# A change to a kernel

A Trainium2 kernel in raw Bass. Each change is traced through the code before it is run; then its result is given, and at the end why.

## The inputs

From the reference program:

~~~python
D_MODEL = 1024
BATCH = 1
SEQ = 256
DEPTH = 2
GRID_W = 64
CTX_LEN = 256
N_MIXERS = 4
Q_BLOCK = 128
CHUNK = 64
ROPE_THETA = 10000.0
NORM_EPS = 1e-6
N_MOD = 9
D_FF = 2816
DIFF_HEADS = 8
DIFF_HEAD_DIM = D_MODEL // DIFF_HEADS // 2
RET_HEADS = 4
RET_KEY_DIM = D_MODEL // RET_HEADS
RET_VAL_DIM = 2 * D_MODEL // RET_HEADS
HGRN_EXPAND = 128
HGRN_HEADS = D_MODEL // HGRN_EXPAND
HGRN_KEY_DIM = HGRN_EXPAND
HGRN_VAL_DIM = D_MODEL // HGRN_HEADS
GQA_HEAD_DIM = 128
GQA_Q_HEADS = D_MODEL // GQA_HEAD_DIM
GQA_KV_HEADS = 2
GQA_GROUP = GQA_Q_HEADS // GQA_KV_HEADS
kernel_name = "hybrid_interleaved_diffusion_trunk"
_drawn_inputs = setup_inputs
def setup_inputs(seed: int = 0) -> dict:
    key = jax.random.key(seed)
    ks = jax.random.split(key, 32)
    D, F = D_MODEL, D_FF
    cnt = [len(range(m, DEPTH, N_MIXERS)) for m in range(N_MIXERS)]
    nA, nB, nC, nD = cnt
    def nrm(i, shape, scale):
        return jax.random.normal(ks[i], shape, jnp.float32) * scale
    gqa_in = D + 2 * GQA_KV_HEADS * GQA_HEAD_DIM
    return {
        "x": nrm(0, (BATCH, SEQ, D), 1.0),
        "c": nrm(1, (BATCH, D), 1.0),
        "ctx": nrm(2, (BATCH, CTX_LEN, D), 1.0),
        "c_ctx": nrm(3, (D,), 1.0),
        "mod_w": nrm(4, (DEPTH, D, N_MOD * D), 0.5 * D ** -0.5),
        "mod_b": nrm(5, (DEPTH, N_MOD * D), 0.02),
        "ffn1_w13": nrm(6, (DEPTH, D, 2 * F), D ** -0.5),
        "ffn1_w2": nrm(7, (DEPTH, F, D), F ** -0.5),
        "ffn2_w13": nrm(8, (DEPTH, D, 2 * F), D ** -0.5),
        "ffn2_w2": nrm(9, (DEPTH, F, D), F ** -0.5),
        "diff_w_in": nrm(10, (nA, D, 3 * D), D ** -0.5),
        "diff_w_out": nrm(11, (nA, D, D), D ** -0.5),
        "diff_lambda": nrm(12, (nA, 4, DIFF_HEAD_DIM), 0.1),
        "diff_subln_g": 1.0 + nrm(13, (nA, 2 * DIFF_HEAD_DIM), 0.02),
        "ret_w_in": nrm(14, (nB, D, 6 * D), D ** -0.5),
        "ret_w_out": nrm(15, (nB, 2 * D, D), (2 * D) ** -0.5),
        "ret_decay_exp": 5.0 + jnp.arange(RET_HEADS, dtype=jnp.float32) + nrm(16, (nB, 2, RET_HEADS), 0.1),
        "hgrn_w_in": nrm(17, (nC, D, 5 * D), D ** -0.5),
        "hgrn_w_out": nrm(18, (nC, D, D), D ** -0.5),
        "hgrn_lb_logits": nrm(19, (DEPTH, D), 0.1),
        "hgrn_norm_g": 1.0 + nrm(20, (nC, HGRN_VAL_DIM), 0.02),
        "gqa_w_in": nrm(21, (nD, D, gqa_in), D ** -0.5),
        "gqa_w_out": nrm(22, (nD, D, D), D ** -0.5),
        "gqa_q_norm_g": 1.0 + nrm(23, (nD, GQA_HEAD_DIM), 0.02),
        "gqa_k_norm_g": 1.0 + nrm(24, (nD, GQA_HEAD_DIM), 0.02),
        "final_norm_g": 1.0 + nrm(25, (D,), 0.02),
    }
def setup_inputs(seed=0):
    import zlib
    import numpy as np
    out = dict(_drawn_inputs(seed))
    spreads = {}
    factors = {'diff_lambda': 3.766, 'diff_subln_g': 8.0, 'final_norm_g': 2.808}
    for name, (base, spread) in spreads.items():
        noise = np.random.default_rng([zlib.crc32(name.encode()), seed]).standard_normal(out[name].shape)
        drawn = base * np.exp(spread * noise) if base else spread * noise
        out[name] = __import__('jax').numpy.asarray(drawn.astype(out[name].dtype))
    for name, factor in factors.items():
        out[name] = (out[name] * factor).astype(out[name].dtype)
    return out
~~~

## The kernel

This version passes the check below. Parts that the changes do not touch are left out, as marked.

~~~python
from contextlib import ExitStack
import concourse.bass as bass
from concourse import mybir
import numpy as np
ALU = mybir.AluOpType
ACT = mybir.ActivationFunctionType
AX = mybir.AxisListType
F32 = mybir.dt.float32
F32R = mybir.dt.float32r
P = 128
D = 1024
DT = D // P
LAT = 256
CTX = 256
TOK = LAT + CTX
# ... lines 16 to 25 left out
CW = 256
W2_ROWS = (6, 5, 6, 5)
UP_PAIRS = F // CW
# ... lines 29 to 32 left out
AT_VALUES, AT_SUM, AT_SPREAD = 6, 9, 11
AT_SQUARE, AT_HI = 7, 12
V_STEPS = 4 * (DH - 1) + AT_HI + 1
RH = 4
RK = 256
# ... lines 38 to 44 stand in the diff
def rope_rows(n_tokens, head_dim):
    nq = head_dim // 4
    t = np.arange(n_tokens, dtype=np.float32)
    row, col = np.floor(t / GRID_W).astype(np.float32), np.mod(t, GRID_W).astype(np.float32)
    inv = np.float32(THETA) ** (-np.arange(nq, dtype=np.float32) * np.float32(2.0) / np.float32(head_dim // 2))
# ... lines 50 to 70 left out
def plan():
    phases = []
    at = dict(q=0, s=0, n=0, x=0, u=0, xh=0, unit=START_UNITS)
    def add(kind, q=0, s=0, n=0, x=0, u=0, **kw):
        phases.append(dict(kind=kind, **at, **kw))
        at["unit"] += kw.get("units", 0)
# ... lines 77 to 108 left out
def trunk(nc, x, c, ctx_in, c_ctx, mod_w, mod_b, f1_w13, f1_w2, f2_w13, f2_w2, diff_w_in, diff_w_out,
          diff_lambda, diff_subln_g, ret_w_in, ret_w_out, ret_decay_exp, final_norm_g, consts, out):
    phases = plan()
    pairs_total = phases[-1]["q"]
    with ExitStack() as stack:
        def sb(name, shape, dt=F32, where=stack):
            return where.enter_context(nc.sbuf_tensor(name, shape, dt))
        def sem(name):
            return stack.enter_context(nc.semaphore(name))
# ... lines 118 to 120 left out
        raw = sb("raw", [P, 2, 8, CW])
        wh = sb("wh", [P, 2, 8, CW], F32R)
        wl = sb("wl", [P, 2, 8, CW], F32R)
        tmp = sb("tmp", [P, 5, TOK])
# ... lines 125 to 128 left out
        cond = sb("cond", [P, DT, 2])
# ... lines 130 to 135 left out
        acc = tmp[:, 4, :].rearrange("p (j c) -> p j c", j=2)
        modw = sb("modw", [P, 2 * DT * P])
        modw_slot = modw[:].rearrange("p (s k c) -> p s k c", s=2, k=DT // 2)
# ... lines 139 to 165 left out
        stage = [part(DT, CW) for _ in range(START_UNITS)]
# ... lines 167 to 194 left out
        pt = stack.enter_context(nc.psum_tensor("pt", [P, 8, TOK], F32))
        SUM, BC = 7, 6
        raw_landed = [sem("raw_landed0"), sem("raw_landed1")]
        hi_ready = sem("hi_ready")
        lo_ready = sem("lo_ready")
        chunk_done = sem("chunk_done")
        first_tile_done = sem("first_tile_done")
        evac = [sem("evac0"), sem("evac1")]
        u_hi_done, u_ready = sem("u_hi_done"), sem("u_ready")
        x_ready = sem("x_ready")
        x_hi_done = sem("x_hi_done")
        normed, affine = sem("normed"), sem("affine")
        sq_ready, sq_added = sem("sq_ready"), sem("sq_added")
        sum_ready, var_ready, rstd_ready = sem("sum_ready"), sem("var_ready"), sem("rstd_ready")
        bcast_ready = sem("bcast_ready")
# ... lines 210 to 215 stand in the diff
        ones_ready, turned, unturned = sem("ones_ready"), sem("turned"), sem("unturned")
        cond_ready, h_loaded = sem("cond_ready"), sem("h_loaded")
        lam_step, lam_exp = sem("lam_step"), sem("lam_exp")
        rope_landed, swapped, rope_terms, roped = (sem("rope_landed"), sem("swapped"), sem("rope_terms"),
                                                   sem("roped"))
        scored, topped, shifted, exped = sem("scored"), sem("topped"), sem("shifted"), sem("exped")
        share_step, mixed, probs_turned, probs_ready = (sem("share_step"), sem("mixed"), sem("probs_turned"),
                                                        sem("probs_ready"))
        pv_done, o_copied, o_squared, o_summed = sem("pv_done"), sem("o_copied"), sem("o_squared"), sem("o_summed")
        hvar_ready, hrstd_ready, hbcast_ready = sem("hvar_ready"), sem("hrstd_ready"), sem("hbcast_ready")
        o_scaled, o_hi = sem("o_scaled"), sem("o_hi")
        g_step, g_act, expo_ready = sem("g_step"), sem("g_act"), sem("expo_ready")
        dec_sum, dec_exp, dec_done = sem("dec_sum"), sem("dec_exp"), sem("dec_done")
        rscored, rprobs, rpv, rcopied, rsquared, rsummed = (sem("rscored"), sem("rprobs"), sem("rpv"),
                                                            sem("rcopied"), sem("rsquared"), sem("rsummed"))
        rvar, rrstd, rdiag, rbcast, rscaled = sem("rvar"), sem("rrstd"), sem("rdiag"), sem("rbcast"), sem("rscaled")
        gated, gate_hi = sem("gated"), sem("gate_hi")
        y_done, y_turned, y_copied, stored = sem("y_done"), sem("y_turned"), sem("y_copied"), sem("stored")
# ... lines 234 to 249 stand in the diff
            def load(n, slot, pair, src, rows=8, first=False):
                if not first:
                    sp.wait_ge(lo_ready, n - 1)
                sp.dma_start(raw[:, slot, 0:rows, :], src).then_inc(raw_landed[slot], 16)
            def column(v, j):
                return v[:, :, j, :] if isinstance(j, int) else v[:, :, bass.ds(j, 1), :].rearrange("p k j c -> p k (j c)")
            sp.dma_start(keep[:], consts[:, 0:C_KEEP]).then_inc(keep_landed, 16)
            for k, src in enumerate((c, c_ctx.rearrange("(a n) -> a n", a=1), final_norm_g.rearrange("(a n) -> a n", a=1))):
# ... lines 258 to 266 left out
            for g in range(START_UNITS):
                sp.dma_start(stage[g], unit_v[0][:, :, g, :]).then_inc(stage_landed[g], 16)
            for ph in phases:
                kind, q0 = ph["kind"], ph["q"]
                if kind == "up":
                    v = w13[ph["f"]][ph["L"]].rearrange("(k p) (a j c) -> a p k j c", p=P, a=2, c=CW)
                    def pair(i, first=False):
                        for s in range(2):
                            load(2 * (q0 + i) + s, s, q0 + i, column(v[s], i), first=first)
                    if q0 == 0:
                        pair(0, first=True)
                    with sp.Fori(0 if q0 else 1, UP_PAIRS) as i:
                        pair(i)
                elif kind == "down":
                    v = (w2[ph["f"]][ph["L"]] if ph["f"] else (diff_w_out if ph["L"] == 0 else ret_w_out)[0]).rearrange(
                        "(k p) (j c) -> p k j c", p=P, c=CW)
                    nc_ = len(ph["rows"])
# ... lines 284 to 290 left out
                elif kind in ("diff_qk", "diff_v", "ret_q", "ret_k", "ret_v", "ret_gate"):
                    w, col0, count = {"diff_qk": (diff_w_in, 0, 4), "diff_v": (diff_w_in, 2 * D, 2),
# ... lines 293 to 310 left out
        def _(pool):
            nc.gpsimd.memset(ones[:], 1.0).then_inc(ones_ready, 1)
            nc.gpsimd.memset(nhalf, -0.5).then_inc(ones_ready, 1)
            def clear(n, units=0):
                if n:
                    pool.wait_ge(sum_ready, n)
                    pool.wait_ge(unit_summed, units)
                nc.gpsimd.memset(ssq, 0.0).then_inc(sq_added, 1)
            def add(n, e, T):
                pool.wait_ge(sq_ready, DT * n + e + 1)
                pool.wait_ge(sq_added, (1 + POOLED) * n + e + 1)
                nc.gpsimd.tensor_tensor(ssq[:, 0:T], ssq[:, 0:T], tmp[:, e % 2, 0:T], ALU.add).then_inc(sq_added, 1)
# ... lines 323 to 325 left out
            for ph in phases:
                kind = ph["kind"]
                if kind in ("norm", "final"):
# ... lines 329 to 333 left out
                if kind == "norm":
                    T = ph["T"]
                    for k in range(DT):
                        pool.wait_ge(affine, ph["xh"] + T // LAT * (k + 1))
                        pool.wait_ge(x_hi_done, ph["xh"] + T // LAT * (k + 1))
                        nc.gpsimd.tensor_tensor(xl[:, k, 0:T], tmp[:, 2 + k % 2, 0:T], xh[:, k, 0:T].bitcast(F32),
                                                ALU.subtract).then_inc(x_ready, 1)
                if ph.get("units"):
# ... lines 342 to 348 stand in the diff
                        pool.dma_start(modw_slot[:, e], src).then_inc(mod_landed[e], 16)
                    if kind == "up" and ph["L"] == 0 and ph["f"] == 2:
                        pool.wait_ge(probs_turned, V)
                    for e in range(2):
                        fetch(u0, e, u0 // (MODT // 2))
                    for L in range(DEPTH):
                        a = max(u0 + 1, L * MODT // 2)
                        b = min(u0 + ph["units"], (L + 1) * MODT // 2)
                        if a < b:
                            with pool.Fori(a, b) as u:
                                for e in range(2):
                                    fetch(u, e, L)
                if kind == "down":
                    n, T = ph["n"], ph["T"]
                    clear(n, ph["unit"])
                    for e in range(POOLED):
                        add(n, e, T)
                elif kind == "diff_attn":
                    for h in range(DH):
# ... lines 368 to 371 left out
                        nc.gpsimd.tensor_tensor(xl[:, h, :], tmp[:, 2 + h % 2, :], xh[:, h, :].bitcast(F32),
                                                ALU.subtract).then_inc(x_ready, 1)
                elif kind == "ret_attn":
                    pool.wait_ge(rvar, 1)
                    nc.gpsimd.tensor_tensor(hrstd[:, 0:2 * RH], hvar[:, 0:2 * RH], nhalf.to_broadcast([P, 2 * RH]),
# ... lines 377 to 387 stand in the diff
                else:
                    act.wait_ge(chunk_done, n + 1)
            def square(n, e, slot, d, T):
                nc.scalar.activation(tmp[:, slot, 0:T], row(hT, d)[:, 0:T], ACT.Square).then_inc(sq_ready, 1)
            act.wait_ge(turned, 1)
            nc.scalar.activation(cond[:, :, 0], pt[:, 4, 0:DT], ACT.Silu).then_inc(cond_ready, 1)
            nc.scalar.activation(cond[:, :, 1], pt[:, 4, DT:2 * DT], ACT.Silu).then_inc(cond_ready, 1)
            nc.scalar.copy(gcols[:], pt[:, 4, 2 * DT:3 * DT + 1]).then_inc(cond_ready, 1)
            for d in range(DT):
                act.wait_ge(h_loaded, d + 1)
# ... lines 398 to 403 stand in the diff
                kind, q0, s0, T = ph["kind"], ph["q"], ph["s"], ph.get("T")
                if kind == "norm":
                    n, x0, m0 = ph["n"], ph["x"], ph["L"] * MODT + 3 * ph["sub"] * DT
                    act.wait_ge(cols_ready, 2 * n + 1)
                    act.wait_ge(unit_ready, units_of(ph["L"], 3 * ph["sub"] + 1))
                    for k in range(DT):
                        act.wait_ge(normed, DT * n + k + 1)
                        for b in range(T // LAT):
                            nc.scalar.activation(xh[:, k, b * LAT:(b + 1) * LAT], tmp[:, k % 2, b * LAT:(b + 1) * LAT],
                                                 ACT.Identity, bias=modT[:, m0 + k, b:b + 1],
                                                 scale=sc1[:, k, b:b + 1]).then_inc(x_hi_done, 1)
                elif kind == "up":
                    def pair(i):
                        for t in range(2):
                            tile_done(s0 + i, 0, t, 2 * (q0 + i))
                            nc.scalar.activation(tmp[:, t, 0:T], pt[:, t, 0:T], ACT.Silu).then_inc(evac[0], 1)
                        split(q0 + i + 1, 0)
                        for t in range(2):
                            act.wait_ge(evac[1], 2 * (s0 + i) + t + 1)
                            nc.scalar.copy(row(uh, 2 * i + t)[:, 0:T], tmp[:, 2 + t, 0:T]).then_inc(u_hi_done, 1)
                        split(q0 + i + 1, 1)
                    pair(0)
                    with act.Fori(1, UP_PAIRS) as i:
                        pair(i)
                elif kind == "down":
                    nc_, n = len(ph["rows"]), ph["n"]
                    def two_tiles(i):
                        for g in range(2):
                            for e in range(nc_):
                                c_ = g * nc_ + e
                                chunk = 2 * q0 + 2 * nc_ * i + c_
                                if e == nc_ - 1:
                                    for t in range(2):
                                        act.wait_ge(evac[g], 2 * (s0 + i) + t + 1)
# ... lines 438 to 452 stand in the diff
                        for s in range(2):
                            for t in range(2):
                                tile_done(s0 + i, s, t, 2 * (q0 + i) + s)
                                nc.scalar.copy(row(dst, 4 * i + 2 * s + t)[:, 0:T], pt[:, 2 * s + t, 0:T]).then_inc(evac[s], 1)
                            split(q0 + i + 1, s)
                elif kind in ("diff_v", "ret_v"):
                    dst, count = (vd, 2) if kind == "diff_v" else (vr, 4)
                    with act.Fori(0, count) as i:
                        for s in range(2):
                            for b in range(2):
                                tile_done(s0 + i, s, b, 2 * (q0 + i) + s)
                                nc.scalar.copy(dst[:, 2 * b:2 * b + 2, bass.ds((2 * i + s) * CW, CW)],
                                               pt[:, 2 * s + b, :].rearrange("p (a c) -> p a c", a=2)).then_inc(evac[s], 1)
                            split(q0 + i + 1, s)
                elif kind == "diff_attn":
# ... lines 468 to 478 left out
                    def turn_out(u, b):
# ... lines 480 to 483 left out
                        nc.scalar.copy(aTd[:, u % 2, k0:k0 + nt, b * P:(b + 1) * P],
                                       pt[:, 4 + b, k0 * P:(k0 + nt) * P].rearrange("p (k c) -> p k c", k=nt)).then_inc(probs_ready, 1)
                    def square_o(h):
# ... lines 487 to 489 left out
                        nc.scalar.activation(tmp[:, h % 2, :], orawd[:, h, :], ACT.Square).then_inc(o_squared, 1)
                    def hi_o(h):
                        act.wait_ge(o_scaled, h + 1)
                        nc.scalar.copy(xh[:, h, :], tmp[:, 2 + h % 2, :]).then_inc(o_hi, 1)
# ... lines 494 to 501 left out
                elif kind == "ret_attn":
# ... lines 503 to 515 left out
                    for h in range(RH):
# ... lines 517 to 520 left out
                        for k in range(2):
                            nc.scalar.activation(dec[:, h % 2, 2 + k], gap, ACT.Exp, scale=lgam[:, h:h + 1],
                                                 bias=bias_f[:, 2 * h + k:2 * h + k + 1]).then_inc(dec_exp, 1)
                            nc.scalar.activation(tmp[:, 2 + h % 2, k * LAT:(k + 1) * LAT], gap, ACT.Exp,
# ... lines 525 to 529 left out
                elif kind == "ret_gate":
                    def gate_pair(i):
                        for s in range(2):
                            for t in range(2):
                                tile_done(s0 + i, s, t, 2 * (q0 + i) + s)
                                nc.scalar.activation(tmp[:, t, 0:LAT], pt[:, 2 * s + t, 0:LAT], ACT.Silu).then_inc(evac[s], 1)
                            for t in range(2):
                                act.wait_ge(gated, 4 * i + 2 * s + t + 1)
                                nc.scalar.copy(row(oh, 4 * i + 2 * s + t), tmp[:, 2 + t, 0:LAT]).then_inc(gate_hi, 1)
                            split(q0 + i + 1, s)
                    gate_pair(0)
                    with act.Fori(1, 4) as i:
# ... lines 542 to 550 stand in the diff
                else:
                    dve.wait_ge(chunk_done, n + 1)
            def unit(u, at, w, landed):
                for k in range(DT):
                    if k % (DT // 2) == 0:
                        dve.wait_ge(*landed(k // (DT // 2)))
                    for j in range(2):
                        if k:
                            dve.wait_ge(unit_step, UNIT_STEPS * u + 2 * k + j - 1)
                            nc.vector.scalar_tensor_tensor(at[:, j], w(k), cond[:, k, j:j + 1], at[:, j],
                                                           ALU.mult, ALU.add).then_inc(unit_step, 1)
                        else:
                            nc.vector.tensor_scalar(at[:, j], w(k), cond[:, k, j:j + 1], None, ALU.mult).then_inc(unit_step, 1)
            def unit_bias(u, position, at):
                dve.wait_ge(unit_summed, position + 1)
                two = slice(2 * u, 2 * u + 2) if isinstance(u, int) else bass.ds(2 * u, 2)
                nc.vector.tensor_tensor(modT[:, two, :], at.rearrange("p (t j) -> p t j", t=2),
# ... lines 568 to 574 stand in the diff
            def mean(dst, src, width):
                return nc.vector.tensor_scalar(dst, src, 1.0 / width, EPS, ALU.mult, ALU.add)
            def norm_mean(n, T):
                dve.wait_ge(sum_ready, n + 1)
                blocks = T // P
# ... lines 580 to 583 left out
            def gate_columns(ph):
                L, sub = ph["L"], ph["sub"]
                m0 = L * MODT + (3 * sub + 2) * DT
                dve.wait_ge(unit_ready, units_of(L, 3 * sub + 2))
# ... lines 588 to 597 left out
                nc.vector.tensor_copy(hT[:, d, :], pt[:, d % 4, :]).then_inc(h_loaded, 1)
            dve.wait_ge(rows_landed, 16 * 8)
            nc.vector.tensor_tensor(lamp, lamr[:, 0:4:2, :], lamr[:, 1:4:2, :], ALU.mult).then_inc(lam_step, 1)
            dve.wait_ge(lam_step, 1)
            nc.vector.tensor_reduce(lam2, lamp, AX.X, ALU.add).then_inc(lam_step, 1)
# ... lines 603 to 620 stand in the diff
                    n, T = ph["n"], T or LAT
                    if kind == "norm":
                        L, first = ph["L"], 3 * ph["sub"]
                        m0 = L * MODT + (first + 1) * DT
                        dve.wait_ge(unit_ready, units_of(L, first + 1))
# ... lines 626 to 629 left out
                    if kind == "final":
# ... lines 631 to 638 left out
                        continue
                    halves = T // LAT
                    m0 = L * MODT + first * DT
                    dve.wait_ge(cols_ready, 2 * n + 1)
                    for k in range(DT):
                        if k >= 2:
                            dve.wait_ge(x_hi_done, ph["xh"] + halves * (k - 1))
                        nc.vector.tensor_tensor(tmp[:, k % 2, 0:T], hT[:, k, 0:T], pt[:, BC, 0:T], ALU.mult).then_inc(normed, 1)
# ... lines 647 to 656 left out
                elif kind == "up":
                    u0 = ph["unit"]
                    def pair(i, units, unit_first=False):
# ... lines 660 to 673 left out
                        for t in range(2):
                            dve.wait_ge(u_hi_done, ph["u"] + 2 * i + t + 1)
                            nc.vector.tensor_tensor(row(ul, 2 * i + t)[:, 0:T], tmp[:, 2 + t, 0:T],
                                                    row(uh, 2 * i + t)[:, 0:T].bitcast(F32), ALU.subtract).then_inc(u_ready, 1)
                        rest(2 * (q0 + i + 1) + 1, 1)
                    pair(0, False, unit_first=ph["units"] > 0)
                    beside = 1 + ph["units"] // 2
                    if beside > 1:
                        with dve.Fori(1, beside) as i:
                            pair(i, True)
                        late_bias(u0 + ph["units"] - 1, u0 % 2)
                    if beside < UP_PAIRS:
                        with dve.Fori(beside, UP_PAIRS) as i:
                            pair(i, False)
# ... lines 688 to 690 left out
                elif kind == "down":
                    nc_ = len(ph["rows"])
                    dve.wait_ge(cols_ready, 2 * ph["n"])
                    def two_tiles(i):
                        for g in range(2):
                            for e in range(nc_):
                                c_ = g * nc_ + e
                                chunk = 2 * q0 + 2 * nc_ * i + c_
                                if e == nc_ - 1:
                                    for t in range(2):
                                        tile_done(s0 + i, g, t, chunk)
                                        d = 4 * i + 2 * g + t
                                        for b in range(T // LAT):
                                            cut = slice(b * LAT, (b + 1) * LAT)
                                            ins = nc.vector.scalar_tensor_tensor(
                                                row(hT, d)[:, cut], pt[:, 2 * g + t, cut], row(gate, d)[:, b:b + 1],
# ... lines 707 to 713 stand in the diff
                    for i in range(4):
                        rest(2 * (q0 + i + 1), 0)
                        if i < ph["units"]:
                            late_unit(ph["unit"] + i)
                        rest(2 * (q0 + i + 1) + 1, 1)
                        if i < ph["units"]:
                            late_bias(ph["unit"] + i, (ph["unit"] + i) % 2)
                elif kind in ("ret_q", "ret_k"):
                    with dve.Fori(0, 2) as i:
                        for s in range(2):
                            rest(2 * (q0 + i + 1) + s, s)
                elif kind in ("diff_v", "ret_v"):
                    diff = kind == "diff_v"
                    per, count, base = (4, 2, 0) if diff else (2, 4, 16)
                    cos_sin = (lambda t: (droped[:, 0], droped[:, 1])) if diff else (lambda t: (rroped[:, 0, t % 2], rroped[:, 1, t % 2]))
                    def rope(r, bank, tile, table):
                        cos, sin = table
                        dve.wait_ge(swapped, r + 1)
                        nc.vector.tensor_tensor(tmp[:, bank % 2, 0:LAT], pt[:, bank, 0:LAT], sin, ALU.mult).then_inc(rope_terms, 1)
                        nc.vector.tensor_tensor(tile, tile, cos, ALU.mult).then_inc(rope_terms, 1)
                        dve.wait_ge(rope_terms, 2 * r + 2)
                        nc.vector.tensor_tensor(tile, tile, tmp[:, bank % 2, 0:LAT], ALU.add).then_inc(roped, 1)
# ... lines 736 to 738 left out
                    with dve.Fori(0, count) as i:
# ... lines 740 to 745 left out
                elif kind == "diff_attn":
                    dve.wait_ge(lam_exp, 1)
                    nc.vector.tensor_tensor(neglam, lam_e[:, 1:2], lam_e[:, 0:1], ALU.subtract).then_inc(lam_step, 1)
# ... lines 749 to 795 left out
                elif kind == "ret_attn":
                    y = hvar[:, 0:2 * RH]
                    step = [1]
                    def link(ins, wait=True):
                        step[0] += 1
                        ins.then_inc(g_step, 1)
                        if wait:
                            dve.wait_ge(g_step, step[0])
# ... lines 804 to 806 left out
                    link(nc.vector.tensor_tensor(left, left, y, ALU.subtract), wait=False)
# ... lines 808 to 834 left out
                    for h in range(RH):
# ... lines 836 to 840 left out
                        nc.vector.tensor_tensor(dec[:, h % 2, 2:4], dec[:, h % 2, 2:4],
                                                tmp[:, 2 + h % 2, :].rearrange("p (k t) -> p k t", k=2), ALU.add).then_inc(dec_done, 1)
# ... lines 843 to 870 left out
                elif kind == "ret_gate":
                    dve.wait_ge(rscaled, RH)
                    def gate_pair(i):
                        for s in range(2):
# ... lines 875 to 879 left out
                            for t in range(2):
                                tile = 4 * i + 2 * s + t
                                dve.wait_ge(gate_hi, tile + 1)
                                nc.vector.tensor_tensor(row(ol, tile), tmp[:, 2 + t, 0:LAT], row(oh, tile).bitcast(F32),
                                                        ALU.subtract).then_inc(x_ready, 1)
# ... lines 885 to 888 left out
        def _(pe):
            def products(s, out_set, nk, hi, lo, T, start, stop, between=None, by_row=None):
                def one(t, k, parts):
# ... lines 892 to 894 left out
                    if "hi" in parts:
                        nc.tensor.matmul(bank, wh[:, s, k, cut], hi(k), start=a, stop=False)
                        nc.tensor.matmul(bank, wl[:, s, k, cut], hi(k), start=False, stop=False)
                    if "lo" in parts:
                        return nc.tensor.matmul(bank, wh[:, s, k, cut], lo(k), start=False, stop=b)
# ... lines 900 to 915 left out
                        between()
                    for k in range(nk):
                        b = one(1, k, ("hi", "lo"))
                b.then_inc(chunk_done, 1)
# ... lines 920 to 931 stand in the diff
                for t in range(2):
                    for j in range(2):
                        ins = nc.tensor.matmul(out_[:, 2 * t + j:2 * t + j + 1], at[:, j, t * P:(t + 1) * P], ones[:, 0:1],
                                               start=True, stop=True)
# ... lines 936 to 942 stand in the diff
                hi, lo = x_tiles(T)
                for s in range(2):
                    pe.wait_ge(lo_ready, 2 * (ph["q"] + i) + s + 1)
                    claim(s, ph["s"] + i)
                    if first and s == 0:
# ... lines 948 to 955 left out
            def norm_sums(n, T, units=0):
                if units:
                    pe.wait_ge(unit_ready, units)
                pe.wait_ge(sq_added, (1 + POOLED) * (n + 1))
                squares = [ssq] + [tmp[:, e % 2, :] for e in range(POOLED, DT)]
                steps = [(e, b) for e in range(len(squares)) for b in range(T // P)]
                if n == 0:
                    pe.wait_ge(sq_ready, DT)
                    steps.sort(key=lambda step: step[1])
                for e, b in steps:
                    if n and e and b == 0:
                        pe.wait_ge(sq_ready, DT * n + POOLED + e)
                    ins = nc.tensor.matmul(sum_bank(n, b), squares[e][:, b * P:(b + 1) * P], ones[:, 0:1],
                                           start=(e == 0), stop=(e == len(squares) - 1))
                ins.then_inc(sum_ready, 1)
            def norm_spread(n, T):
                pe.wait_ge(rstd_ready, n + 1)
                for b in range(T // P):
                    ins = nc.tensor.matmul(pt[:, BC, b * P:(b + 1) * P], rstd[:, b:b + 1].broadcast_to([P, P]), ident,
                                           start=True, stop=True)
                ins.then_inc(bcast_ready, 1)
            def turn(dst, src):
                n = src.shape[0]
                return nc.tensor.transpose(dst, src, ident[0:n, 0:n])
            pe.wait_ge(keep_landed, 16)
            pe.wait_ge(rows_landed, 16 * 8)
            turn(pt[:, 4, 0:3 * DT + 1], crows[0:3 * DT + 1, :]).then_inc(turned, 1)
            for L in range(DEPTH):
                turn(pt[:, 5 + L, 0:MODT], brows[0:MODT, L, :]).then_inc(turned, 1)
            pe.wait_ge(xrows_landed, 16 * TT)
            for d in range(DT):
                if d >= 4:
                    pe.wait_ge(h_loaded, d - 3)
                for n in range(TT):
                    ins = turn(pt[:, d % 4, n * P:(n + 1) * P], xrows[:, n, d * P:(d + 1) * P])
                ins.then_inc(turned, 1)
            pe.wait_ge(cond_ready, 3)
# ... lines 993 to 1009 stand in the diff
                    n, T = ph["n"], T or LAT
                    if n:
                        norm_sums(n, T, ph["unit"])
                        norm_spread(n, T)
                    if kind == "final":
                        for b in range(2):
                            for d in range(DT):
# ... lines 1017 to 1020 left out
                                turn(pt[:, e % 4, 0:P], ylast[:, d, b * P:(b + 1) * P]).then_inc(y_turned, 1)
                elif kind == "up":
                    x0 = ph["x"] - DT
                    u0 = ph["unit"]
                    linear_pair(ph, 0, T, True, x0)
                    beside = 1 + ph["units"] // 2
                    if beside > 1:
                        with pe.Fori(1, beside) as i:
                            linear_pair(ph, i, T, False, x0, [(u0 + 2 * i - 2, u0 % 2), (u0 + 2 * i - 1, (u0 + 1) % 2)])
                        sum_late(u0 + ph["units"] - 1, u0 % 2)
                    if beside < UP_PAIRS:
                        with pe.Fori(beside, UP_PAIRS) as i:
                            linear_pair(ph, i, T, False, x0)
                elif kind in ("diff_qk", "ret_q", "ret_k", "ret_gate"):
                    count, T = {"diff_qk": (4, TOK), "ret_q": (2, LAT), "ret_k": (2, TOK), "ret_gate": (4, LAT)}[kind]
# ... lines 1036 to 1038 left out
                    if kind == "diff_qk":
                        for i in range(1, count):
                            u = ph["unit"] + i - 1
                            linear_pair(ph, i, T, False, None, [(u, u % 2)])
                        pe.wait_ge(unit_ready, ph["unit"] + ph["units"])
# ... lines 1044 to 1046 left out
                elif kind in ("diff_v", "ret_v"):
                    diff = kind == "diff_v"
                    per, count, base = (4, 2, 0) if diff else (2, 4, 16)
                    def natural_pair(i, first):
                        for s in range(2):
                            pe.wait_ge(lo_ready, 2 * (q0 + i) + s + 1)
# ... lines 1053 to 1060 left out
                            for n in range(TT):
                                at = pt[:, 2 * s + n // 2, (n % 2) * CW:(n % 2 + 1) * CW]
                                cut = slice(n * P, (n + 1) * P)
                                for k in range(DT):
                                    nc.tensor.matmul(at, xh[:, k, cut], wh[:, s, k, :], start=(k == 0), stop=False)
                                    nc.tensor.matmul(at, xh[:, k, cut], wl[:, s, k, :], start=False, stop=False)
                                    ins = nc.tensor.matmul(at, xl[:, k, cut], wh[:, s, k, :], start=False, stop=(k == DT - 1))
                                if n == 1:
                                    ins.then_inc(first_tile_done, 1)
                            ins.then_inc(chunk_done, 1)
# ... lines 1071 to 1073 left out
                elif kind == "diff_attn":
                    def score(u, b):
# ... lines 1076 to 1079 left out
                        for j in range(2):
                            half = slice(j * DD, (j + 1) * DD)
                            ins = nc.tensor.matmul(pt[:, 2 * b + j, 0:nk],
                                                   qk[half, h, g * LAT + b * P:g * LAT + (b + 1) * P],
                                                   qk[half, DH + h, k0:k0 + nk], start=True, stop=True)
                        ins.then_inc(scored, 1)
                    def turn_probs(u, b):
# ... lines 1087 to 1090 left out
                        for k in range(k0, TT):
                            ins = turn(pt[:, 4 + b, k * P:(k + 1) * P], ex(u, b)[:, 0, (k - k0) * P:(k - k0 + 1) * P])
                        ins.then_inc(probs_turned, 1)
                    def values(u):
# ... lines 1095 to 1099 left out
                        for k in range(k0, TT):
                            ins = nc.tensor.matmul(pt[:, 6, g * LAT:(g + 1) * LAT], vd[:, k, h * P:(h + 1) * P],
                                                   aTd[:, u % 2, k, :], start=(k == k0), stop=(k == TT - 1))
                        ins.then_inc(pv_done, 1)
                    def sum_head(h):
# ... lines 1105 to 1107 left out
                        for b in range(TT):
                            ins = nc.tensor.matmul(pt[:, SUM, b:b + 1], tmp[:, h % 2, b * P:(b + 1) * P],
                                                   ones[:, 0:1], start=True, stop=True)
                        ins.then_inc(o_summed, 1)
# ... lines 1112 to 1114 left out
                    def spread_head(h):
                        pe.wait_ge(hrstd_ready, h + 1)
                        for b in range(TT):
                            column = hrstd[:, TT * h + b:TT * h + b + 1]
                            ins = nc.tensor.matmul(pt[:, SUM, b * P:(b + 1) * P], column.broadcast_to([P, P]), ident,
                                                   start=True, stop=True)
                        ins.then_inc(hbcast_ready, 1)
# ... lines 1122 to 1131 left out
                elif kind == "ret_attn":
                    def score_r(h):
# ... lines 1134 to 1136 left out
                        for k in range(TT):
                            for e in range(2):
                                ins = nc.tensor.matmul(pt[:, b0 + k // 2, (k % 2) * LAT:(k % 2 + 1) * LAT],
                                                       kr[:, 2 * h + e, k * P:(k + 1) * P], qr[:, 2 * h + e, :],
                                                       start=(e == 0), stop=(e == 1))
                        ins.then_inc(rscored, 1)
                    def values_r(h):
# ... lines 1144 to 1146 left out
                        for e in range(4):
                            for k in range(TT):
                                ins = nc.tensor.matmul(pt[:, 4 + e // 2, (e % 2) * LAT:(e % 2 + 1) * LAT],
                                                       vr[:, k, h * RV + e * P:h * RV + (e + 1) * P], aTr[:, h % 2, k, :],
                                                       start=(k == 0), stop=(k == TT - 1))
                        ins.then_inc(rpv, 1)
                    def sum_r(h):
                        pe.wait_ge(rsquared, h + 1)
                        for b in range(2):
                            for e in range(4):
                                at = e * LAT + b * P
                                ins = nc.tensor.matmul(pt[:, SUM, 2 * h + b:2 * h + b + 1],
                                                       tmp[:, at // TOK, at % TOK:at % TOK + P], ones[:, 0:1],
                                                       start=(e == 0), stop=(e == 3))
                        ins.then_inc(rsummed, 1)
# ... lines 1162 to 1172 left out
                    for h in range(RH):
# ... lines 1174 to 1176 left out
                        nc.tensor.matmul(pt[:, 6 + h % 2, 0:LAT], ones[:], tmp[:, h % 2, 0:LAT], start=True, stop=True).then_inc(rbcast, 1)
                elif kind == "down":
                    nc_, x0, u0 = len(ph["rows"]), ph["x"], ph["u"]
# ... lines 1180 to 1186 left out
                    with pe.Fori(0, 2) as i:
                        for g in range(2):
                            claim(g, s0 + i)
                            k0 = 0
                            for e, rows_ in enumerate(ph["rows"]):
                                c_ = g * nc_ + e
                                pe.wait_ge(lo_ready, 2 * q0 + 2 * nc_ * i + c_ + 1)
# ... lines 1194 to 1222 left out
~~~

## The check

Each version is built for the chip and then run in the instruction-level simulator with its race detector on. The run must end, and the outputs must be finite and agree with the reference within bounds. A version can fail by a data race, a semaphore race, a deadlock, NaN or inf, wrong values, a read of memory that it has not written, or a refusal by the build. The simulator fills memory that was never written with NaN and refuses most reads of bytes that still belong to an earlier tile.

## Change 1, to the kernel above

~~~diff
--- before.py
+++ after.py
@@ -38,7 +38,12 @@
 RV = 512
 UNITS = DEPTH * MODT // 2
 START_UNITS = 2 * DT // 2
-START_ORDER = (1, 0, 3, 2, 5, 4, 7, 6)
+START_DVE = (0, 3, 6)
+START_PE = (("rows", 1), ("norm sums", 0), ("rows", 2), ("columns", 1), ("sum", 0), ("rows", 4), ("columns", 2),
+            ("norm spread", 0), ("rows", 5), ("columns", 4), ("sum", 3), ("rows", 7), ("columns", 5), ("sum", 6),
+            ("columns", 7))
+START_ORDER = [u for step, u in START_PE if step in ("columns", "sum")]
+START_EARLY = 2
 UNIT_STEPS = 2 * DT
 UP_UNITS = 2 * UP_PAIRS - 1
 G_STEPS = 18
@@ -210,6 +215,7 @@
         cols_ready = sem("cols_ready")
         mod_landed = [sem("mod_landed0"), sem("mod_landed1")]
         unit_step = sem("unit_step")
+        rows_made, rows_copied = sem("rows_made"), sem("rows_copied")
         unit_summed, unit_ready = sem("unit_summed"), sem("unit_ready")
         stage_landed = [sem(f"stage_landed{n}") for n in range(START_UNITS)]
         keep_landed, xrows_landed, rows_landed = sem("keep_landed"), sem("xrows_landed"), sem("rows_landed")
@@ -234,16 +240,24 @@
         w13 = {1: f1_w13, 2: f2_w13}
         w2 = {1: f1_w2, 2: f2_w2}
         unit_v = [mod_w[L].rearrange("(k p) (m c) -> p k m c", p=P, c=CW) for L in range(DEPTH)]
-        start_mine = START_UNITS // 2
+        others = START_UNITS - len(START_DVE)
         def units_of(L, group):
             return (L * MODT + (group + 1) * DT) // 2
+        def rows_after(ph, i, c_):
+            count = len(ph["rows"])
+            return ph["rows"][(c_ + 2) % count] if 2 * count * i + c_ + 2 < 4 * count else DT
         def ex(u, b):
             return (ex_even, ex_odd)[u % 2][:, b]
         def masses(u, b):
             at = 4 * (u % 2) + 2 * b
             return mass[:, at:at + 2]
-        def start_sum(position):
-            return pt[:, (4, 5, 0, 1, 2, 3)[position % 6], 0:4]
+        start_rows = [u for step, u in START_PE if step == "rows"]
+        def start_row(u):
+            return tmp[0:2, 2 + start_rows.index(u) % 2, 0:CW]
+        def start_bank(u):
+            return pt[:, u % 6, :]
+        def start_sum(u):
+            return start_bank(u)[:, 0:4]
         block = stack.enter_context(nc.Block())
         @block.sync
         def _(sp):
@@ -342,7 +356,7 @@
                     u0 = ph["unit"]
                     def fetch(u, e, L):
                         if not (isinstance(u, int) and u == START_UNITS):
-                            pool.wait_ge(unit_step, UNIT_STEPS * (u - 1 - start_mine) + UNIT_STEPS // 2 * (e + 1))
+                            pool.wait_ge(unit_step, UNIT_STEPS * (u - 1 - others) + UNIT_STEPS // 2 * (e + 1))
                         j = u - L * MODT // 2
                         src = unit_v[L][:, e * DT // 2:(e + 1) * DT // 2]
                         src = src[:, :, j, :] if isinstance(j, int) else src[:, :, bass.ds(j, 1), :].rearrange("p k m c -> p k (m c)")
@@ -377,11 +391,11 @@
                                             ALU.pow).then_inc(rrstd, 1)
         @block.scalar
         def _(act):
-            def split(pair, s, first=False):
+            def split(pair, s, first=False, rows=DT):
                 act.wait_ge(raw_landed[s], 16 * (pair + 1))
                 if not first:
                     act.wait_ge(chunk_done, 2 * pair + s - 1)
-                nc.scalar.copy(wh[:, s], raw[:, s]).then_inc(hi_ready, 1)
+                nc.scalar.copy(wh[:, s, 0:rows], raw[:, s, 0:rows]).then_inc(hi_ready, 1)
             def tile_done(set_use, s, t, n):
                 if t == 0:
                     act.wait_ge(first_tile_done, 2 * set_use + s + 1)
@@ -398,6 +412,11 @@
                 if d >= 2:
                     act.wait_ge(sq_added, d)
                 square(0, d, d % 2, d, TOK)
+            for position, u in enumerate(start_rows):
+                act.wait_ge(rows_made, position + 1)
+                if position >= 2:
+                    act.wait_ge(unit_summed, START_ORDER.index(start_rows[position - 2]) + 1)
+                nc.scalar.copy(start_row(u), start_bank(u)[0:2, CW:2 * CW]).then_inc(rows_copied, 1)
             for s in range(2):
                 split(0, s, first=True)
             for ph in phases:
@@ -438,15 +457,10 @@
                                         act.wait_ge(sq_added, (1 + POOLED) * n + 4 * i + 2 * g + t)
                                         square(n, None, t, 4 * i + 2 * g + t, T)
                                 pair = q0 + nc_ * i + c_ // 2 + 1
-                                if isinstance(pair, int) and pair >= pairs_total:
-                                    continue
-                                split(pair, c_ % 2)
-                    if q0 + 2 * nc_ == pairs_total:
-                        for i in range(2):
-                            two_tiles(i)
-                    else:
-                        with act.Fori(0, 2) as i:
-                            two_tiles(i)
+                                if pair < pairs_total:
+                                    split(pair, c_ % 2, rows=rows_after(ph, i, c_))
+                    for i in range(2):
+                        two_tiles(i)
                 elif kind in ("diff_qk", "ret_q", "ret_k"):
                     dst, T = {"diff_qk": (qk, TOK), "ret_q": (qr, LAT), "ret_k": (kr, TOK)}[kind]
                     with act.Fori(0, (2 if kind != "diff_qk" else 4)) as i:
@@ -542,9 +556,10 @@
                         gate_pair(i)
         @block.vector
         def _(dve):
-            def rest(chunk, s):
+            def rest(chunk, s, rows=DT):
                 dve.wait_ge(hi_ready, chunk + 1)
-                nc.vector.tensor_tensor(wl[:, s], raw[:, s], wh[:, s].bitcast(F32), ALU.subtract).then_inc(lo_ready, 1)
+                nc.vector.tensor_tensor(wl[:, s, 0:rows], raw[:, s, 0:rows], wh[:, s, 0:rows].bitcast(F32),
+                                        ALU.subtract).then_inc(lo_ready, 1)
             def tile_done(set_use, s, t, n):
                 if t == 0:
                     dve.wait_ge(first_tile_done, 2 * set_use + s + 1)
@@ -568,7 +583,7 @@
                                         modb[:, two].rearrange("p (t j) -> p t j", j=1).broadcast_to([P, 2, 2]),
                                         ALU.add).then_inc(unit_ready, 1)
             def late_unit(u):
-                unit(u - start_mine, acc, lambda k: modw_slot[:, k // (DT // 2), k % (DT // 2), :],
+                unit(u - others, acc, lambda k: modw_slot[:, k // (DT // 2), k % (DT // 2), :],
                      lambda e: (mod_landed[e], 16 * (u - START_UNITS + 1)))
             def late_bias(u, odd):
                 unit_bias(u, u, pt[:, 4 + odd, 0:4])
@@ -603,18 +618,18 @@
             nc.vector.tensor_copy(lgam, decr).then_inc(g_step, 1)
             dve.wait_ge(unturned, 2)
             dve.wait_ge(cond_ready, 3)
-            for w in range(start_mine):
+            for w, u in enumerate(START_DVE):
                 if w >= 2:
-                    dve.wait_ge(unit_summed, 2 * (w - 2) + 2)
+                    dve.wait_ge(unit_summed, START_ORDER.index(START_DVE[w - 2]) + 1)
                 if w == 1:
                     norm_mean(0, TOK)
-                if w == start_mine - 1:
-                    rest(0, 0)
-                    for position in range(2):
-                        unit_bias(START_ORDER[position], position, start_sum(position))
-                unit(w, start_acc[w % 2], lambda k: stage[2 * w][:, k, :], lambda e: (stage_landed[2 * w], 16))
-            for position in range(2, START_UNITS):
-                unit_bias(START_ORDER[position], position, start_sum(position))
+                if w == len(START_DVE) - 1:
+                    for position in range(START_EARLY):
+                        unit_bias(START_ORDER[position], position, start_sum(START_ORDER[position]))
+                unit(w, start_acc[w % 2], lambda k: stage[u][:, k, :], lambda e: (stage_landed[u], 16))
+            rest(0, 0)
+            for position in range(START_EARLY, START_UNITS):
+                unit_bias(START_ORDER[position], position, start_sum(START_ORDER[position]))
             for ph in phases:
                 kind, q0, s0, T = ph["kind"], ph["q"], ph["s"], ph.get("T")
                 if kind in ("norm", "final"):
@@ -707,7 +722,7 @@
                                                 row(hT, d)[:, cut], ALU.mult, ALU.add)
                                         ins.then_inc(evac[g], 1)
                                 if chunk + 2 < 2 * pairs_total and c_ + 2 * nc_ * i < 4 * nc_ - 1:
-                                    rest(chunk + 2, c_ % 2)
+                                    rest(chunk + 2, c_ % 2, rows=rows_after(ph, i, c_))
                     for i in range(2):
                         two_tiles(i)
                 elif kind == "diff_qk":
@@ -920,12 +935,16 @@
             def claim(s, set_use):
                 if not (isinstance(set_use, int) and set_use == 0):
                     pe.wait_ge(evac[s], 2 * set_use)
-            def start_unit(position, u):
+            def unit_rows(u):
                 pe.wait_ge(stage_landed[u], 16)
+                for k in range(DT):
+                    ins = nc.tensor.matmul(start_bank(u)[0:2, CW:2 * CW], cond[:, k, :], stage[u][:, k, :],
+                                           start=(k == 0), stop=(k == DT - 1))
+                ins.then_inc(rows_made, 1)
+            def unit_columns(u):
+                pe.wait_ge(rows_copied, start_rows.index(u) + 1)
                 for t in range(2):
-                    for k in range(DT):
-                        ins = nc.tensor.matmul(start_sum(position)[:, 2 * t:2 * t + 2], stage[u][:, k, t * P:(t + 1) * P],
-                                               cond[:, k, :], start=(k == 0), stop=(k == DT - 1))
+                    ins = turn(start_sum(u)[:, 2 * t:2 * t + 2], start_row(u)[:, t * P:(t + 1) * P])
                 ins.then_inc(unit_summed, 1)
             def sum_unit(w, at, out_):
                 pe.wait_ge(unit_step, UNIT_STEPS * (w + 1))
@@ -936,7 +955,7 @@
                 ins.then_inc(unit_summed, 1)
             def sum_late(u, odd):
                 pe.wait_ge(unit_ready, u - 1)
-                sum_unit(u - start_mine, acc, pt[:, 4 + odd, 0:4])
+                sum_unit(u - others, acc, pt[:, 4 + odd, 0:4])
             def x_tiles(T):
                 return (lambda k: xh[:, k, 0:T]), (lambda k: xl[:, k, 0:T])
             def linear_pair(ph, i, T, first, x0, units=()):
@@ -993,17 +1012,21 @@
             pe.wait_ge(unturned, 2)
             pe.wait_ge(ones_ready, 1)
             pe.wait_ge(h_loaded, DT)
-            for position, u in enumerate(START_ORDER):
-                if position == 1:
+            for step, u in START_PE:
+                if step == "norm sums":
                     norm_sums(0, TOK)
-                if position == 3:
+                elif step == "norm spread":
                     norm_spread(0, TOK)
-                if position >= 6:
-                    pe.wait_ge(unit_ready, position - 5)
-                if u % 2:
-                    start_unit(position, u)
+                elif step == "rows":
+                    if u >= 6:
+                        pe.wait_ge(unit_ready, START_ORDER.index(u - 6) + 1)
+                    unit_rows(u)
+                elif step == "columns":
+                    unit_columns(u)
                 else:
-                    sum_unit(u // 2, start_acc[u // 2 % 2], start_sum(position))
+                    if u >= 6:
+                        pe.wait_ge(unit_ready, START_ORDER.index(u - 6) + 1)
+                    sum_unit(START_DVE.index(u), start_acc[START_DVE.index(u) % 2], start_sum(u))
             for ph in phases:
                 kind, q0, s0, T = ph["kind"], ph["q"], ph["s"], ph.get("T")
                 if kind in ("norm", "final"):
~~~

### Trace

1. The hunks in order.
 - Constants: `START_DVE`, `START_PE`, derived `START_ORDER`, `START_EARLY`.
 - Semaphores `rows_made`, `rows_copied`.
 - `others` replaces `start_mine`. `rows_after`, `start_row` (tmp slots 2 and 3, partitions 0:2) and `start_bank` (banks `u % 6`) are new.
 - Pool `fetch` threshold uses `others`.
 - ACT `split` gains `rows`. ACT gets a start copy loop. ACT "down" is unrolled.
 - DVE `rest` gains `rows`. The start loop visits units 0, 3, 6, and `rest(0, 0)` moves behind it. DVE "down" passes `rows`.
 - PE: `unit_rows` and `unit_columns` replace `start_unit`. `sum_late` uses `others`. The start loop follows `START_PE`.

2. Order of sums. Filtering "columns" and "sum" gives `START_ORDER` = [1, 0, 2, 4, 3, 5, 6, 7]. `start_rows` = [1, 2, 4, 5, 7], in tmp slots 2, 3, 2, 3, 2. Banks: u1→1, u0→0, u2→2, u4→4, u3→3, u5→5, u6→0, u7→1. All eight units appear once, and each "rows" precedes its "columns".

3. Operands of `unit_rows`. The stationary is `cond[:, k, :]`, [128, 2]. The moving operand is `stage[u][:, k, :]`, [128, 256]. The output is [2, 256] at columns 256:512 of one 2 KiB bank. Contraction is over the same partitions on both sides, so row j equals the sum over k of cond j times the weights. `start=(k == 0)` opens the group, and no other matmul of that bank comes between, because PE issues all eight together. `cond` is ordered by `pe.wait_ge(cond_ready, 3)`, the stage by `stage_landed[u]`.

4. Operands of `unit_columns`. `turn` takes `src` [2, 128] with `ident[0:2, 0:2]` and writes [128, 2] at columns 2t:2t+2. Column 2t+j holds output t*128+p for condition j, which matches `at.rearrange("p (t j) -> p t j", t=2)` in `unit_bias`. Does the second transpose damage the first? The Trainium skill's PSUM page says clearing touches bits, not data, and nothing accumulates here. The layout agrees with the matmul form it replaces.

5. Row slot reuse. Position 2 (u4, slot 2) waits `unit_summed` ≥ index(1)+1 = 1, the inc of columns(1). Position 3 (u5, slot 3) waits ≥ index(2)+1 = 3, columns(2) being the third sum. Position 4 (u7, slot 2) waits ≥ index(4)+1 = 4, columns(4) being the fourth. The inc sits on the last transpose, and that page has matmuls complete in program order. Could columns read before the copy? `rows_copied` ≥ 1, 2, 3, 4, 5 closes it.

6. Bank conflicts. Within one bank the chain is PE rows, ACT copy (`rows_made`), PE columns (`rows_copied`), DVE bias (`unit_summed`). Bank 1 is reused by rows(7) after `unit_ready` ≥ index(1)+1 = 1. Bank 0 is reused by sum(6) after `unit_ready` ≥ index(0)+1 = 2. First uses come after `h_loaded` ≥ DT, `cond_ready` ≥ 3 and `unturned` ≥ 2. The bank of `sum_bank(0, b)` is in left-out lines; the earlier start already cycled through banks 0 to 5, so nothing printed puts it newly in the way.

7. Is there a wait cycle? DVE w=0 does unit 0 and reaches `unit_step` 16. w=1 waits for the norm sums, which PE issues after rows(1) without needing DVE units. It then does unit 3, to 32. PE sum(0) needs 16 and gives `unit_summed` 2. DVE w=2 needs index(0)+1 = 2, then biases units 1 and 0, giving `unit_ready` 2, and does unit 6, to 48. Norm spread needs `rstd_ready`, fed by w=1. Sum(3) needs 32. Rows(7) needs `unit_ready` 1. Sum(6) needs 2 and 48. Every producer lies ahead of its waiter.

8. `rest(0, 0)` waits `hi_ready` ≥ 1, and ACT now issues split(0, 0) only after copying row 7. Row 7 needs `unit_ready` 1 from the w=2 biases. Those come before the moved `rest`, so no loop forms. The counts that the later biases wait for, 3 to 8, depend on neither `lo_ready` nor `hi_ready`.

9. Accumulators. `START_DVE` is [0, 3, 6]; w=2 reuses `start_acc[0]` after `unit_summed` ≥ 2, i.e. sum(0) done. Does `start_acc` overlap tmp slots 2 and 3? Its definition is left out and cannot be settled; `acc` is visibly slot 4.

10. Handover of tmp to the norm phase. DVE writes slots 2 and 3 there; it has passed `unit_summed` ≥ 8 in the last `unit_bias`, so all transposes have read the rows. The squares live in slots 0 and 1, disjoint from the rows.

11. Late counters. `others` = 8 − 3 = 5. Start steps end at 3·16 = 48. Unit 8 has w = 3, starting at 48, and `sum_late` waits 64. Fetch for u=9 waits 16·3 + 8(e+1) = 56 or 64, each half consumed. For a middle case, u=20: late w is 15, start 240; its fetch waits 16·14 + 8 = 232 and 240. Consistent.

12. Banks 4 and 5 for late sums. `sum_late(8)` writes bank 4 after `unit_ready` ≥ 7; unit 4 was biased fourth. Unit 9 takes bank 5 after ≥ 8; unit 5 was biased sixth. Banks 0 and 1 for the first weights pair: ACT waits `unit_ready` ≥ units_of(0, 1) = 16/2 = 8 before writing xh, so a product needing xh follows all biases. The exact x wait in `linear_pair` is left out.

13. Partial rows. For W2_ROWS, count = 4. At i=0, c_=0 the next chunk is 2, rows[2] = 6. At c_=3 it is chunk 5, rows[1] = 5. At i=1, c_=5 the local index is 13, below 14, so chunk 15 gives rows[3] = 5. c_=6 gives 16, not below 16, so DT. Loads use rows of the same chunk. ACT and DVE call the same function with the same c_, so `rest` reads only converted rows.

14. Could a full-width reader meet rows left unsplit? Chunks for the next phase get DT from ACT, and the DVE skip at `4 * nc_ - 1` leaves one chunk that ACT converts with DT. Entering "down", preceding phases still use DT: stale but written raw rows. Printed PE code takes `rows_` from `ph["rows"]`; its products are left out. The case of two adjacent "down" phases does not appear, since a norm or mixer separates them.

15. ACT unrolling. `pair` is an integer and chunk+2 has slot c_ % 2. The waits on `evac[g]`, `raw_landed` and `chunk_done` keep their thresholds. The guard `pair < pairs_total` drops the same final splits as before.

16. Weighing. No fault appears in the printed lines. The riskiest new access is ACT's write of tmp slot 2 for unit 4 over the row of unit 1, closed by `act.wait_ge(unit_summed, START_ORDER.index(start_rows[position - 2]) + 1)`. The residual risk is where `start_acc` lies. The forecast is that the version passes.

Verdict before the run: it passes the check (chance of passing: 85 in 100).

### Result

The version passed the check.

## Why change 1 passed

A near version deadlocked:

~~~text
DeadlockException: Deadlock detected!
simulate(): machine quiescent with 48 timeline(s) still parked — deadlock:
  core 0 I-11063: parked on SemWait { wait: SyncWait { sync_type: semaphore, id: 103, ant_name: Some("lo_ready"), wait_mode: sem_ge_reg, wait_value: None, wait_reg: Some("SP_tmp_80") }, receive_overhead_ns: 0 }
  core 0 I-11136: parked on SemWait { wait: SyncWait { sync_type: semaphore, id: 123, ant_name: Some("unit_step"), wait_mode: sem_ge_reg, wait_value: None, wait_reg: Some("Pool_tmp_825") }, receive_overhead_ns: 8 }
[cut]
~~~

From that version to this one:

~~~diff
--- before.py
+++ after.py
@@ -241,5 +241,5 @@
         w2 = {1: f1_w2, 2: f2_w2}
         unit_v = [mod_w[L].rearrange("(k p) (m c) -> p k m c", p=P, c=CW) for L in range(DEPTH)]
-        start_mine = len(START_DVE)
+        others = START_UNITS - len(START_DVE)
         def units_of(L, group):
             return (L * MODT + (group + 1) * DT) // 2
@@ -357,5 +357,5 @@
                     def fetch(u, e, L):
                         if not (isinstance(u, int) and u == START_UNITS):
-                            pool.wait_ge(unit_step, UNIT_STEPS * (u - 1 - start_mine) + UNIT_STEPS // 2 * (e + 1))
+                            pool.wait_ge(unit_step, UNIT_STEPS * (u - 1 - others) + UNIT_STEPS // 2 * (e + 1))
                         j = u - L * MODT // 2
                         src = unit_v[L][:, e * DT // 2:(e + 1) * DT // 2]
@@ -584,5 +584,5 @@
                                         ALU.add).then_inc(unit_ready, 1)
             def late_unit(u):
-                unit(u - start_mine, acc, lambda k: modw_slot[:, k // (DT // 2), k % (DT // 2), :],
+                unit(u - others, acc, lambda k: modw_slot[:, k // (DT // 2), k % (DT // 2), :],
                      lambda e: (mod_landed[e], 16 * (u - START_UNITS + 1)))
             def late_bias(u, odd):
@@ -624,5 +624,5 @@
                 if w == 1:
                     norm_mean(0, TOK)
-                if w == start_mine - 1:
+                if w == len(START_DVE) - 1:
                     for position in range(START_EARLY):
                         unit_bias(START_ORDER[position], position, start_sum(START_ORDER[position]))
@@ -956,5 +956,5 @@
             def sum_late(u, odd):
                 pe.wait_ge(unit_ready, u - 1)
-                sum_unit(u - start_mine, acc, pt[:, 4 + odd, 0:4])
+                sum_unit(u - others, acc, pt[:, 4 + odd, 0:4])
             def x_tiles(T):
                 return (lambda k: xh[:, k, 0:T]), (lambda k: xl[:, k, 0:T])
~~~

The riskiest place is the count of units that add to `unit_step`. Only `START_DVE = (0, 3, 6)` now go through `unit`, so the start leaves `unit_step` at 3 · 16 = 48. Unit 8, the first late one, must therefore have w = 3, and `others = START_UNITS - len(START_DVE)` = 5 gives 8 − 5 = 3. DVE's two k = 0 steps bring the count to 49 and 50, and the k = 1, j = 0 wait asks for 48 + 2 − 1 = 49. Pool's fetch of unit 9 asks for 56 and 64, and `sum_late(8)` asks for 64. All are reached.

The near version subtracted `start_mine = len(START_DVE)` = 3. Unit 8 then had w = 5, and DVE's first such wait asked for 81 while the count stood at 50. Pool's fetch of unit 9 asked for 88. The message shows a `unit_step` wait on a Pool register, which fits that fetch, and a `lo_ready` wait on an SP register, likely downstream of DVE's halt; the cut list does not print DVE's own wait. Before the change, 8 − 4 and 4 were equal, so one name served both meanings.

The rule comes from the code: a count that never reaches the awaited value parks the waiter.

The trace in hindsight. The forecast was right. Step 11 decided it: `others` = 5, 48 after the start, 56 or 64 for unit 9 and 64 for `sum_late(8)` all recount. It left out DVE's own wait in `unit`, 49, which is also met. No printed number is false. Steps 6, 9, 12 and 14 rested partly on left-out lines: `sum_bank`, where `start_acc` lies, the x wait in `linear_pair`, and the order of phases. Step 13 took the load's row counts, also left out, as given. The passing run settles these doubts for the simulator only; the chip was not run.

To carry over. When a change alters how many start units step a shared semaphore, recompute the offset in every later wait as units skipped (total minus those that step it), and check the first late unit's awaited value against the count the start really leaves.
